# A change to a kernel

A Trainium2 kernel in raw Bass. Each change is traced through the code before it is run; then its result is given, and at the end why.

## The inputs

From the reference program:

~~~python
D_MODEL = 1024
BATCH = 1
SEQ = 512
DEPTH = 2
DEC_BATCH = 8
DEC_SEQ = 1
PAST_LEN = 1024
PAGE_SIZE = 128
HEAD_DIM = 64
A_HEADS = 4
A_KV_HEADS = 2
IDX_HEADS = 4
IDX_DIM = 64
TOPK_MAX = 256
B_HEADS = 4
C_HEADS = 4
D_HEADS = 4
D_GROUPS = 2
D_STATE = 128
D_CONV = 4
D_FF = 2816
FFN_CONV = 3
N_BRANCH = 4
ROPE_THETA = 10000.0
Q_BLOCK = 128
CHUNK = 128
EPS = 1e-6
NEG = -1e30
A_Q = A_HEADS * HEAD_DIM
A_KV = A_KV_HEADS * HEAD_DIM
A_IQ = IDX_HEADS * IDX_DIM
B_W = B_HEADS * HEAD_DIM
C_W = C_HEADS * HEAD_DIM
D_W = D_HEADS * HEAD_DIM
D_BC = D_GROUPS * D_STATE
D_CONV_CH = D_W + 2 * D_BC
IN_SPLITS = (A_Q, A_KV, A_KV, A_IQ, IDX_DIM, IDX_HEADS, B_W, B_W, B_W, C_W, C_W, C_W, C_HEADS, C_HEADS, C_W, D_W, D_CONV_CH, D_HEADS, N_BRANCH * D_MODEL)
IN_W = sum(IN_SPLITS)
kernel_name = 'hybrid_dsa_stickbreak_mlstm_ssd_convffn_step'
f32 = jnp.float32
~~~

The reference program's inputs, by name, type and shape:

~~~text
x_prompt: float32 [1, 512, 1024]
x_sample: float32 [8, 1, 1024]
cache_a_k: float32 [2, 80, 128, 2, 64]
cache_a_v: float32 [2, 80, 128, 2, 64]
cache_a_kidx: float32 [2, 80, 128, 64]
cache_b_k: float32 [2, 80, 128, 4, 64]
cache_b_v: float32 [2, 80, 128, 4, 64]
state_c_C: float32 [2, 8, 4, 64, 64]
state_c_n: float32 [2, 8, 4, 64]
state_c_m: float32 [2, 8, 4]
state_d_conv: float32 [2, 8, 3, 768]
state_d_ssm: float32 [2, 8, 4, 64, 128]
state_ffn_conv: float32 [2, 8, 2, 5632]
page_table: int32 [8, 8]
norm_mix_pre: float32 [2, 1024]
norm_mix_post: float32 [2, 1024]
w_in: float32 [2, 1024, 7760]
c_b_i: float32 [2, 4]
c_b_f: float32 [2, 4]
c_norm: float32 [2, 256]
d_conv_w: float32 [2, 4, 768]
d_conv_b: float32 [2, 768]
d_dt_bias: float32 [2, 4]
d_A_log: float32 [2, 4]
d_D: float32 [2, 4]
d_norm: float32 [2, 256]
w_br_a: float32 [2, 256, 1024]
w_br_b: float32 [2, 256, 1024]
w_br_c: float32 [2, 256, 1024]
w_br_d: float32 [2, 256, 1024]
w_out: float32 [2, 1024, 1024]
norm_ffn_pre: float32 [2, 1024]
norm_ffn_post: float32 [2, 1024]
ffn_up: float32 [2, 1024, 5632]
ffn_conv_w: float32 [2, 3, 5632]
ffn_conv_b: float32 [2, 5632]
ffn_down: float32 [2, 2816, 1024]
~~~

## The kernel

This version passes the check below. Parts that the changes do not touch are left out, as marked.

~~~python
import concourse.bass as bass
from concourse import mybir
from contextlib import ExitStack
L = 2
NPR = 512
NSM = 8
TOK = NPR + NSM
HALF = TOK // 2
DM = 1024
KD = DM // 128
DFF = 2816
JF = DFF // 128
NT = NPR // 128
PAGES = 8
PAST = 1024
POOL = 80
# ... lines 17 to 19 left out
RING = 4
SLOT = 8 * 128
# ... lines 22 to 26 left out
NPROJ = 29
IKD = 29
NF = 31
MERGED = 23
T_SM, T_AV, T_BV, T_CK, T_CV, T_XX, T_XB = -1, 0, 1, 3, 5, 7, 9
# ... lines 32 to 35 left out
NV = 268
# ... lines 37 to 48 left out
C_SIN = C_COS + TOK
NC_ = C_SIN + TOK
OFF = [0, 512, 896, 1152]
TRI_W = 1280
# ... lines 53 to 58 stand in the diff
        self.sem, self.per, self.n = sem, per, 0
    def nth(self, l, k):
        return self.sem, l * self.per + k + 1
    def all(self, l):
        return self.sem, (l + 1) * self.per
def trunk_kernel(nc, x_in, pages, consts, vecs, states, c_state, d_state, k_c, v_c,
# ... lines 65 to 73 left out
    with ctx:
        def sb(name, shape, dt=f32):
            return ctx.enter_context(nc.sbuf_tensor(name, shape, dt))
        signals = []
        def sig(name, per):
            s = Signal(ctx.enter_context(nc.semaphore(name)), per)
            signals.append((name, s))
            return s
# ... lines 82 to 87 stand in the diff
        WH = sb("WH", [128, 2, SLOT], f32r)
        WL = sb("WL", [128, 2, SLOT], f32r)
        T = sb("T", [128, 11 * NT * 128 - 4 * SLOT])
        R = sb("R", [128, RING, SLOT])
        S = sb("S", [128, 5, TOK])
        with nc.sbuf_tensor("B1", [128, TRI_W], f32) as B1, nc.sbuf_tensor("B2", [128, TRI_W], f32) as B2, \
                nc.sbuf_tensor("B3", [128, TRI_W], f32) as B3:
            pass
        XL = sb("XL", [128, KD, TOK], f32r)
        K = sb("K", [128, NC_])
        V = sb("V", [128, L, NV])
# ... lines 99 to 101 left out
        PT = sb("PT", [1, NSM * PAGES], mybir.dt.int32)
        DO = sb("DO", [128, 6, 11])
        FO = sb("FO", [128, 2 * JF, 10])
# ... lines 105 to 125 left out
        PS = ctx.enter_context(nc.psum_tensor("PS", [128, 8, 512], f32))
        def kc(col, n=128, p0=0, p1=128):
            return K[p0:p1, col:col + n]
        def pair(b):
            return PS[:, b:b + 2, 0:HALF]
        def halves(ap):
            return ap.rearrange("p (a t) -> p a t", a=2)
        def bblock(i, first=0):
            bank, col = ((4, 0), (5, 0), (6, 0), (6, 256))[i]
            return PS[:, bank, col + first:col + NPR - 128 * i]
        PTR = (B3[:, 512:1024], S[:, 4, 0:512])
        ident = kc(C_ID)
        eps = K[:, C_EPS:C_EPS + 1]
        one = K[:, C_ONE:C_ONE + 1]
        loaded = sig("inputs_loaded", 0)
        pt_loaded = sig("page_table_loaded", 0)
        st_loaded = sig("states_loaded", 3 * 16)
        slot_full = [sig(f"slot{i}_full", 0) for i in range(RING)]
        tile_used = sig("tile_used", NPROJ + 2 * NU + 40 + 8 + 44 + 22)
        xt_ready = sig("normalised_ready", 16)
# ... lines 146 to 153 stand in the diff
        sum_ready = sig("sum_of_squares_ready", 2)
        root_ready = sig("root_ready", 4)
        norm_out = sig("norm_applied", 32)
        proj_out = sig("projection_copied", NPROJ)
# ... lines 158 to 256 left out
        br_used = sig("branch_merged", 32)
        up_evac = sig("up_copied", 2 * JF)
        fcv = sig("ffn_conv_done", 2 * JF)
        gl_done = sig("gelu_done", JF)
        h_ready = sig("hidden_ready", JF)
        dn_done = sig("down_chunk_done", 8)
# ... lines 263 to 267 left out
        tiles_per = tile_used.per
        FIRST = {"K": CUT, "V": NPROJ + NU, "gate": NPROJ + 2 * NU, "out": NPROJ + 2 * NU + 40,
                 "up": NPROJ + 2 * NU + 48, "down": NPROJ + 2 * NU + 92}
        full_at, at = [], [0] * RING
        for l in range(L):
            for n in range(tiles_per):
                cache = CUT <= n < CUT + NU or FIRST["V"] <= n < FIRST["gate"]
                at[(l * tiles_per + n) % RING] += 32 if cache else 16
                full_at.append(at[(l * tiles_per + n) % RING])
        def slot(l, n):
            return R[:, (l * tiles_per + n) % RING, :]
        def proj(c):
            return c if c < CUT else c + NU
# ... lines 281 to 291 stand in the diff
            sp.dma_start(PT[:, :], pages).then_inc(pt_loaded.sem, 16)
            for dst, src in ((X[:, :, :], x_in), (K[:, :], consts), (V[:, :, :], vecs)):
                sp.dma_start(dst, src).then_inc(loaded.sem, 16)
            sp.wait_ge(pt_loaded.sem, 16)
            def room(l, n):
                m = l * tiles_per + n
                if m >= RING:
                    sp.wait_ge(tile_used.sem, m - RING + 1)
# ... lines 300 to 314 stand in the diff
                sp.dma_start(ST[:, :], states[l]).then_inc(st_loaded.sem, 16)
                sp.dma_start(CS[:, :, :, :], c_state[l]).then_inc(st_loaded.sem, 16)
# ... lines 317 to 326 stand in the diff
                    tile(l, FIRST["gate"] + 5 * d + 4, w_br[l, d], 1024)
                for d in range(KD):
                    tile(l, FIRST["out"] + d, w_out[l, d], 1024)
                for j in range(2 * JF):
                    tile(l, FIRST["up"] + j, w_up[l, j], 1024)
                for j in range(JF):
                    tile(l, FIRST["down"] + j, w_down[l, j], SLOT)
            sp.wait_ge(norm_out.sem, L * norm_out.per)
            sp.dma_start(y_out, X[:, :, :]).then_inc(stored.sem, 16)
            sp.wait_ge(stored.sem, N_STORES_UPTO[L])
        @block.tensor
# ... lines 338 to 365 stand in the diff
                    i = mm(PS[:, 4 + a, 0:HALF], kc(C_ONE), S[:, 2, a * HALF:(a + 1) * HALF], start=True, stop=True)
                i.then_inc(sum_ready.sem, 1)
            def norm_sum_chunks(l, j):
                for k in range(KD):
                    pe.wait_ge(*sq_ready.nth(l, 8 * j + k))
                    for a in range(2):
                        i = mm(PS[:, 4 + a, 0:HALF], kc(C_ONE), S[:, k % 2, a * HALF:(a + 1) * HALF],
                               start=k == 0, stop=k == KD - 1)
# ... lines 374 to 385 left out
            def cached_values(l, b):
                for u in range(UPS * b, UPS * b + UPS):
                    t = u - UPS * b
                    n = FIRST["V"] + u
                    pe.wait_ge(*full(l, n))
                    for jj in range(2):
                        j, v0 = 2 * t + jj, V_REC * jj
                        mm(PS[:, 3, 4 * b:4 * b + 4], slot(l, n)[:, v0:v0 + 128],
                           PA[:, 32 * j + 4 * b:32 * j + 4 * b + 4], start=j == 0, stop=j == 7,
                           skip_group_check=True)
                        for c in range(2):
                            o = 32 + 16 * c + 2 * b
                            ins = mm(PS[:, 3, o:o + 2], slot(l, n)[:, v0 + 128 + 128 * c:v0 + 256 + 128 * c],
                                     PA[:, 256 + 32 * j + 4 * b + 2 * c:256 + 32 * j + 4 * b + 2 * c + 2],
                                     start=False, stop=j == 7, skip_group_check=True)
                    ins.then_inc(tile_used.sem, 1)
            for l in range(L):
                norm_sum_chunks(l, 0)
# ... lines 404 to 410 stand in the diff
                    if i >= 2:
                        pe.wait_ge(*perm_used.nth(l, i - 2))
                    if i < 2:
                        pe.wait_ge(*root_ready.nth(l, 0))
                    for a in range(2):
                        if i < 5:
                            ins = mm(PS[:, 4 + 2 * (i % 2) + a, 0:HALF], kc(C_PERM),
                                     F[:, c, a * HALF:(a + 1) * HALF], start=True, stop=True)
                        else:
                            ins = mm(PS[:, 4 + 2 * (i % 2) + a, 0:HALF], kc((C_DUP1, C_DUP2)[i - 5], 128, 0, 64),
                                     F[0:64, c, a * HALF:(a + 1) * HALF], start=True, stop=True)
# ... lines 422 to 428 left out
                for u in range(NU):
                    b, t = divmod(u, UPS)
                    n = FIRST["K"] + u
                    pe.wait_ge(*full(l, n))
                    rec = slot(l, n).rearrange("p (j k c) -> p k j c", j=2, k=4)
                    bank, col = 4 + t // 2, 256 * (t % 2)
                    st = b == 0 and t % 2 == 0
                    end = b == NSM - 1
                    mm(PS[0:32, bank, col:col + 256], QI[:, b, :], rec[0:64, 3], start=st, stop=end,
                       skip_group_check=True)
                    mm(PS[32:64, bank, col:col + 256], QA[:, b, :], rec[:, 0], start=st, stop=end,
# ... lines 440 to 445 left out
                    for c in range(2):
                        ins = mm(PS[64:96, bank, col:col + 256], QB[:, c, b, :], rec[:, 1 + c],
                                 start=st and c == 0, stop=end and c == 1, skip_group_check=True)
                    ins.then_inc(tile_used.sem, 1)
                finish(mm(PS[0:32, 7, 0:8], K[64:68, C_AIW:C_AIW + 32], F[64:68, SM, NPR:TOK],
                          start=True, stop=True), sx_done)
                for c in range(CUT, NPROJ):
# ... lines 453 to 459 left out
                    elif c == CUT + 1:
                        for j in range(PAGES):
                            ins = nc.tensor.transpose(PS[:, 6, 32 * j:32 * j + 32], SF[64:96, 128 * j:128 * j + 128],
                                                      K[64:96, C_ID + 64:C_ID + 96])
                        finish(ins, sb_zt)
                    elif c == CUT + 4:
# ... lines 466 to 472 left out
                for bank, lo, hi in ((4, 0, 512), (5, 512, 1024), (7, 1024, 1025)):
                    ins = mm(PS[32:64, bank, 0:hi - lo], K[0:8, C_EB:C_EB + 32], T[0:8, lo:hi],
# ... lines 475 to 477 left out
                for j in range(PAGES):
                    nc.tensor.transpose(PS[:, 4, 32 * j:32 * j + 32], SF[32:64, 128 * j:128 * j + 128],
                                        K[32:64, C_ID + 32:C_ID + 64])
                finish(mm(PS[:, 7, 0:32], K[32:64, C_ONE:C_ONE + 128], DG[32:64, :], start=True, stop=True), sa_tr)
# ... lines 482 to 484 left out
                for i, (src, dst) in enumerate(TO_TM):
                    if i >= 4:
                        pe.wait_ge(*tm_ready.nth(l, i - 4))
                    pe.wait_ge(*(xbc_ready.nth(l, src - XX) if src >= XX else proj_out.nth(l, src)))
# ... lines 489 to 518 left out
                for s in range(8):
# ... lines 520 to 525 left out
                    bank = 2 * (s % 2)
# ... lines 527 to 545 left out
                for v in range(8):
# ... lines 547 to 576 left out
                    nb = 0 if v < 4 else c
# ... lines 578 to 608 left out
                for t in range(NT):
                    c, r0 = t // 2, 64 * (t % 2)
                    w = 128 * (t + 1)
                    for h in range(4):
# ... lines 613 to 615 left out
                        elif t:
# ... lines 617 to 673 left out
                pe.wait_ge(*xl_again.nth(l, 3))
                for d in range(KD):
                    nb = FIRST["gate"] + 5 * d + 4
                    for br, o in enumerate((AQ, BQ, CQ, DZ)):
# ... lines 678 to 684 stand in the diff
                        if q >= 2:
                            pe.wait_ge(*br_used.nth(l, q - 2))
                        for k in range(2):
                            for a in range(2):
                                ins = mm(PS[:, 4 + 2 * (q % 2) + a, 0:HALF],
# ... lines 690 to 723 stand in the diff
                                pe.wait_ge(*dn_done.nth(l, d))
                                pe.sem_inc(tile_used.sem, 1)
                        elif e == 7:
                            ins.then_inc(tile_used.sem, 1)
                norm_sum(l, 3)
        @block.scalar
        def _(act):
            A = nc.scalar.activation
            def do(ins, s=act_own):
                ins.then_inc(s.sem, 1)
                s.n += 1
                act.wait_ge(s.sem, s.n)
            stores = [0]
# ... lines 737 to 742 stand in the diff
                    if k >= 2:
# ... lines 744 to 755 stand in the diff
                    act.wait_ge(*xt_ready.nth(l, 8 * half + k))
                    do(A(XH[:, k, :], S[:, k % 2, :], ACT.Copy), xh_ready)
            def root(l, j):
                act.wait_ge(*(sum_ready.nth(l, j // 2) if j % 2 else sq_summed.nth(l, 4 * j + 7)))
                do(A(halves(S[:, 3, :]), pair(4), ACT.Sqrt, bias=eps, scale=1.0 / DM), root_ready)
            for l in range(L):
                if l == 0:
                    squares(l, 0, lambda k: None)
                    split(l, 0)
                    split(l, 1)
                else:
                    squares(l, 0, lambda k: act.wait_ge(*norm_out.nth(l - 1, 24 + k)))
                root(l, 0)
# ... lines 769 to 771 left out
                for c in range(NPROJ):
                    act.wait_ge(*tile_done(l, proj(c)))
                    if c + 2 < NPROJ and c + 2 not in (CUT, CUT + 1):
# ... lines 775 to 780 stand in the diff
                        do(A(wide(SF[0:32, 0:1024]), PS[0:32, 4:6, :], ACT.Relu))
                        do(A(SF[0:32, 1024:1025], PS[0:32, 6, 0:1], ACT.Relu))
                        do(A(wide(SF[32:64, 0:1024]), PS[32:64, 4:6, :], ACT.Copy))
                        do(A(SF[32:64, 1024:1025], PS[32:64, 6, 0:1], ACT.Copy))
                        do(A(wide(SF[64:96, 0:1024]), PS[64:96, 4:6, :], ACT.Copy), sb_zc)
                    elif c == CUT:
                        act.wait_ge(*sx_done.nth(l, 1))
                        do(A(wide(T[0:8, 0:1024]), PS[0:8, 4:6, :], ACT.Copy))
                        do(A(T[0:8, 1024:1025], PS[0:8, 7, 0:1], ACT.Copy), sx_score)
                    elif c == CUT + 1:
                        act.wait_ge(*sb_zt.nth(l, 0))
                        do(A(S[:, 3, 0:256], PS[:, 6, 0:256], ACT.Copy))
# ... lines 793 to 795 left out
                    elif c == CUT + 6:
# ... lines 797 to 802 left out
                do(A(PA[:, 0:256], PS[:, 4, 0:256], ACT.Copy), sa_trc)
                if l:
                    act.wait_ge(stored.sem, N_STORES_UPTO[l - 1])
                for c in range(7):
                    if c < 6:
                        if c >= 2:
                            pass
                        else:
                            act.wait_ge(*rope_done.nth(l, 5))
                        do(A(S[:, c % 2, :], F[:, XX + c, :], ACT.Identity,
                             bias=V[:, l, V_DCB + c:V_DCB + c + 1],
                             scale=V[:, l, V_DCW + 4 * c + 3:V_DCW + 4 * c + 4]), cv_init)
                    if c >= 1:
                        act.wait_ge(*cv_done.nth(l, c - 1))
                        do(A(DO[:, c - 1, :], F[:, XX + c - 1, NPR - 3:TOK], ACT.Copy), cv_saved)
                        do(A(F[:, XX + c - 1, :], S[:, (c - 1) % 2, :], ACT.Silu), xbc_ready)
                for i, (src, dst) in enumerate(TO_TM):
                    act.wait_ge(*tm_done.nth(l, i))
                    src_t = PS[:, 4 + i % 4, :].rearrange("p (t c) -> p t c", c=128)
                    if dst == T_SM:
                        do(A(SMT[:, :, 48:64], src_t[:, :, 64:80], ACT.Copy), tm_ready)
                    else:
                        do(A(TM[:, dst, :, :], src_t, ACT.Copy), tm_ready)
# ... lines 826 to 829 left out
                do(A(NEGA[:, 4:8], V[:, l, V_AL:V_AL + 4], ACT.Exp), sm_ln)
                act.wait_ge(*sm_tr.nth(l, 0))
                do(A(SROW[0:96, :], PS[0:96, 5, :], ACT.Copy), sm_row)
                act.wait_ge(*sm_g.nth(l, 0))
                do(A(SROW[0:4, :], SROW[0:4, :], ACT.Copy, scale=-1.0))
                do(A(ML[:, :], MR[:, NPR - 1:NPR], ACT.Copy))
# ... lines 836 to 850 left out
                do(A(SS[:, 17, 0:2], V[:, l, V_SAL:V_SAL + 2], ACT.Exp), r_ln)
# ... lines 852 to 871 left out
                for v in range(8):
                    if v < 7:
                        decays(v + 1)
                    if v in (1, 3):
# ... lines 876 to 879 left out
                        do(A(S[:, 2, :], S[:, 1, :], ACT.Square), c_sq)
                        act.wait_ge(*c_sum.nth(l, c))
                        do(A(halves(S[:, 3, :]), pair(2), ACT.Sqrt, bias=eps, scale=1.0 / HD), c_root)
                for c in range(2):
                    act.wait_ge(*d_y.nth(l, c))
                    do(A(S[:, 2 + c, :], S[:, c, :], ACT.Square), d_sq)
                act.wait_ge(*d_sum.nth(l, 0))
                do(A(halves(S[:, 4, :]), pair(2), ACT.Sqrt, bias=eps, scale=1.0 / 256), d_root)
                do(A(PST[:, :], PS[:, 7, 0:386], ACT.Copy), pst_done)
# ... lines 889 to 897 left out
                for t in range(NT):
# ... lines 899 to 913 left out
                    if t % 2:
                        act.wait_ge(*pv_done.nth(l, t))
                        do(A(F[:, BQ + t // 2, 0:NPR], PS[:, 7, :], ACT.Copy), b_out)
# ... lines 917 to 920 left out
                    for h in range(4):
# ... lines 922 to 925 left out
                        do(A(PTR[h % 2][:, 0:w], PS[:, h % 2, 0:w], ACT.Copy), at_trc)
                    act.wait_ge(*at_pv.nth(l, 4 * t + 3))
                    do(A(F[:, AQ:AQ + 2, 128 * t:128 * t + 128],
# ... lines 929 to 934 stand in the diff
                        split(l, NPROJ + q + 2)
# ... lines 936 to 958 stand in the diff
                for j in range(JF):
                    for g in range(2):
# ... lines 961 to 968 stand in the diff
                            act.wait_ge(*norm_out.nth(l, 23))
                        do(A(halves(S[:, g, :]), pair(2 * (m % 4)), ACT.Copy))
                        do(A(FO[:, ch, :], S[:, g, NPR - 2:TOK], ACT.Copy))
                        if j:
                            act.wait_ge(*h_ready.nth(l, j - 1))
                        do(A(halves(S[:, 2 + g, :]), pair(2 * (m % 4)), ACT.Identity,
                             bias=V[:, l, V_FCB + ch:V_FCB + ch + 1],
                             scale=V[:, l, V_FCW + 3 * ch + 2:V_FCW + 3 * ch + 3]), up_evac)
                    act.wait_ge(*fcv.nth(l, 2 * j + 1))
# ... lines 978 to 984 stand in the diff
            def do(ins, s=dve_own):
                ins.then_inc(s.sem, 1)
                s.n += 1
                dve.wait_ge(s.sem, s.n)
            def tt(out, a, b, op, s=dve_own):
                do(v_.tensor_tensor(out, a, b, op), s)
            def stt(out, a, sc, b, o0, o1, s=dve_own):
                do(v_.scalar_tensor_tensor(out, a, sc, b, o0, o1), s)
            def ts(out, a, s1, s2, o0, o1, s=dve_own):
                do(v_.tensor_scalar(out, a, s1, s2, o0, o1), s)
# ... lines 995 to 1015 stand in the diff
                dve.wait_ge(*root_ready.nth(l, j))
                do(v_.reciprocal(RB[:, :], S[:, 3, :]))
                def rest(k):
                    dve.wait_ge(*xh_ready.nth(l, 4 * j + k))
                    tt(XL[:, k, :], S[:, k % 2, :], XH[:, k, :].bitcast(f32), ALU.subtract, norm_out)
                for k in range(KD):
                    if k >= 2:
                        rest(k - 2)
                    stt(S[:, k % 2, :], X[:, k, :], V[:, l, col + k:col + k + 1], RB[:, :], ALU.mult, ALU.mult,
                        xt_ready)
# ... lines 1026 to 1032 stand in the diff
                    stt(S[:, 4, :], F[:, out + k, :], V[:, l, col + k:col + k + 1], S[:, 3, :], ALU.mult, ALU.mult)
                    tt(X[:, k, :], X[:, k, :], S[:, 4, :], ALU.add, norm_out)
            for l in range(L):
                def vc(col, n=1, p0=0, p1=128):
                    return V[p0:p1, l, col:col + n]
                pre_norm(l, 0, V_NPRE)
                if l == 0:
                    split(l, 0)
                    split(l, 1)
                def rotate(i):
                    dve.wait_ge(*perm_done.nth(l, i))
                    if i < 5:
                        c = [AQ, AQ + 1, AK, IQ, IQ + 1][i]
                        tt(S[:, 0, :], F[:, c, :], kc(C_COS, TOK), ALU.mult)
                        tt(halves(S[:, 1, :]), pair(4 + 2 * (i % 2)), halves(kc(C_SIN, TOK)), ALU.mult, perm_used)
                        tt(F[:, c, :], S[:, 0, :], S[:, 1, :], ALU.add, rope_done)
                    elif i == 5:
                        tt(halves(S[:, 0, :]), pair(6), halves(kc(C_COS, TOK)), ALU.mult, perm_used)
                    else:
                        tt(halves(S[:, 1, :]), pair(4), halves(kc(C_SIN, TOK)), ALU.mult, perm_used)
                        tt(F[:, IKD, :], S[:, 0, :], S[:, 1, :], ALU.add, rope_done)
                for m in range(CUT):
                    if m >= 2:
                        split(l, m)
# ... lines 1057 to 1065 left out
                for h in range(4):
                    r0 = 64 * (h % 2)
                    do(v_.tensor_copy(place(QI[:, :, :], h), F[r0:r0 + 64, IQ + h // 2, NPR:TOK]))
                    do(v_.tensor_copy(place(QB[r0:r0 + 64, h // 2, :, :], h), F[r0:r0 + 64, BQ + h // 2, NPR:TOK]))
                    r0 = 64 * (h // 2)
                    do(v_.tensor_copy(place(QA[r0:r0 + 64, :, :], h), F[r0:r0 + 64, AQ + h % 2, NPR:TOK]),
                       q_pad if h == 3 else dve_own)
                split(l, CUT)
                split(l, CUT + 1)
                dve.wait_ge(*sx_done.nth(l, 0))
                stt(IWW[:, :], PS[0:32, 7, 0:8], 1.0 / 16, K[0:32, C_EM:C_EM + 8], ALU.mult, ALU.mult, sx_iw)
                dve.wait_ge(*sx_score.nth(l, 0))
                m = CUT + 2
                for k in range(TOPK_S // 8):
                    if k % 2 == 0 and m < NPROJ:
                        split(l, m)
# ... lines 1082 to 1090 left out
                while m < NPROJ:
                    split(l, m)
# ... lines 1093 to 1185 left out
                for s in range(8):
                    dve.wait_ge(*r_bc.nth(l, s))
                    bank = 2 * (s % 2)
# ... lines 1189 to 1215 left out
                for v in range(8):
# ... lines 1217 to 1225 left out
                    if v in (1, 3):
# ... lines 1227 to 1230 left out
                        do(v_.tensor_copy(S[:, 1, NPR:TOK], SS[:, 1, 8 * c:8 * c + 8]))
# ... lines 1232 to 1238 left out
                for c in range(2):
                    do(v_.tensor_copy(S[:, 4, NPR:TOK], SS[:, 2, 8 * c:8 * c + 8]))
# ... lines 1241 to 1278 left out
                dve.wait_ge(*tile_done(l, FIRST["V"] + NU - 1))
                tt(OS[:, :], OS[:, :], PS[:, 3, 0:32], ALU.add)
                for h in range(4):
                    r0 = 64 * (h // 2)
                    do(v_.tensor_copy(F[r0:r0 + 64, AQ + h % 2, NPR:TOK], OS[r0:r0 + 64, h:32:4]))
                for h in range(4):
                    r0, c = 64 * (h % 2), h // 2
                    do(v_.tensor_copy(F[r0:r0 + 64, BQ + c, NPR:TOK], PS[r0:r0 + 64, 3, 32 + 16 * c + h % 2:48 + 16 * c:2]),
                       sa_out if h == 3 else dve_own)
                dve.wait_ge(*at_pv.nth(l, 15))
                for k in range(4, KD):
                    stt(S[:, k % 2, :], X[:, k, :], V[:, l, V_NPRE + k:V_NPRE + k + 1], RB[:, :], ALU.mult, ALU.mult)
                    tt(XL[:, k, :], S[:, k % 2, :], XH[:, k, :].bitcast(f32), ALU.subtract, xl_again)
# ... lines 1292 to 1300 stand in the diff
                        dve.wait_ge(*(tile_done(l, FIRST["gate"] + 5 * d + 4) if br == 3
                                      else br_done.nth(l, 3 * d + br)))
                        p = pair(4 + 2 * (q % 2))
                        if br == 0:
                            tt(halves(F[:, MERGED + d, :]), halves(S[:, q % 4, :]), p, ALU.mult, br_used)
# ... lines 1306 to 1318 stand in the diff
                            w = vc(V_FCW + 3 * ch + k)
                            d = 2 - k
                            stt(y[:, d:NPR], u[:, 0:NPR - d], w, y[:, d:NPR], ALU.mult, ALU.add)
                            o = S_FC + 16 * ch + 8 * k
                            stt(y[:, NPR:TOK], ST[:, o:o + 8], w, y[:, NPR:TOK], ALU.mult, ALU.add,
# ... lines 1324 to 1329 stand in the diff
            g_ = nc.gpsimd
            def do(ins, s=pool_own):
                ins.then_inc(s.sem, 1)
                s.n += 1
                pool.wait_ge(s.sem, s.n)
# ... lines 1335 to 1339 left out
            for l in range(L):
# ... lines 1341 to 1345 left out
                for s in range(8):
# ... lines 1347 to 1349 left out
                    id8 = K[0:8, C_ID:C_ID + 8]
# ... lines 1351 to 1361 left out
                for v in range(8):
# ... lines 1363 to 1368 left out
                    src = TM[:, T_CV + c, :, r0:r0 + 64] if v < 4 else TM[:, T_XX + c, :, r0:r0 + 64]
                    for i in range(NT):
                        last = OFF[i] + NPR - 128 * i - 1
                        do(g_.tensor_copy(U4[:, v % 2, i:i + 1], E[:, last:last + 1]))
                    for i in range(NT):
                        do(g_.tensor_scalar(VU[:, v % 2, i, :], src[:, i, :], U4[:, v % 2, i:i + 1], None, ALU.mult),
# ... lines 1375 to 1387 left out
                for k in range(4):
                    rest = T[:, 0:TOK]
                    do(g_.tensor_scalar(rest, X[:, k, :], V[:, l, V_NPRE + k:V_NPRE + k + 1], None, ALU.mult))
                    do(g_.tensor_tensor(rest, rest, RB[:, :], ALU.mult))
                    do(g_.tensor_tensor(XL[:, k, :], rest, XH[:, k, :].bitcast(f32), ALU.subtract), xl_first)
# ... lines 1393 to 1397 left out
def kernel(**inputs):
# ... lines 1399 to 1404 left out
    arr["x"] = x.T.reshape(KD, 128, TOK).transpose(1, 0, 2)
# ... lines 1406 to 1419 left out
    def tiles(m, kk, nn):
        return m.reshape(L, kk, 128, nn, 128).transpose(0, 3, 2, 1, 4).reshape(L, nn, 128, kk * 128)
    arr["w_proj"] = tiles(wp, KD, NPROJ)
    wg = tiles(w[:, :, o_g:], KD, 32).reshape(L, 4, 8, 128, 1024).transpose(0, 2, 1, 3, 4)
    arr["w_gate"] = wg.reshape(L, 32, 128, 1024)
    ra = np.concatenate([64 * h + r(64) for h in (0, 2, 1, 3)])
    brs = [tiles(m, 2, KD) for m in (g["w_br_a"][:, ra], g["w_br_b"], g["w_br_c"], g["w_br_d"])]
    arr["w_br"] = np.concatenate(brs, 3)
# ... lines 1428 to 1434 stand in the diff
    def bcast(v):
        return np.broadcast_to(v[:, None, :], (L, 128, v.shape[1]))
    def heads(v):
        return np.repeat(v.reshape(L, 2, 2), 64, 2).transpose(0, 2, 1)
# ... lines 1439 to 1456 left out
    ka = g["cache_a_k"].reshape(L, POOL, 128, 128).transpose(0, 1, 3, 2)
    kb = g["cache_b_k"].reshape(L, POOL, 128, 2, 128).transpose(3, 0, 1, 4, 2)
    arr["k_c"] = np.concatenate([ka, kb[0], kb[1], np.concatenate([ki, np.zeros_like(ki)], 2)], 3)
    arr["v_c"] = np.concatenate([g["cache_a_v"].reshape(L, POOL, 128, 128),
                                 g["cache_b_v"].reshape(L, POOL, 128, 256)], 3)
# ... lines 1462 to 1473 left out
    for h in range(4):
        k_[[h, 32 + h], C_SEL + 128 * h:C_SEL + 128 * h + 128] = 1
        k_[h, C_SELP + 128 * (h // 2) + 64 * (h % 2):C_SELP + 128 * (h // 2) + 64 * (h % 2) + 64] = 1
        for what in range(3):
            col = C_SELS + 128 * (2 * what + h // 2) + 64 * (h % 2)
            k_[64 + 4 * (what + 1) + h, col:col + 64] = 1
# ... lines 1480 to 1487 left out
    pos = np.concatenate([r(NPR), np.full(NSM, PAST)]).astype(np.float32)
    ang = (inv[i % 32][:, None] * pos[None]).astype(np.float32)
    k_[:, C_COS:C_COS + TOK] = np.cos(ang)
    k_[:, C_SIN:C_SIN + TOK] = np.sin(ang) * np.where(i % 64 < 32, -1.0, 1.0)[:, None]
# ... lines 1492 to 1497 left out
    shapes = {"y_o": (128, KD, TOK), "ka_o": (L, 128, TOK), "va_o": (L, 128, TOK), "ki_o": (L, 64, TOK),
              "kb_o": (L, 128, 2, TOK), "vb_o": (L, 128, 2, TOK), "pc_o": (L, 128, 128), "pn_o": (L, 128, 2),
# ... lines 1500 to 1503 left out
    trunk_kernel(nc, *[dram(n) for n in ("x", "pages", "consts", "vecs", "states", "c_state", "d_state",
                                         "k_c", "v_c", "w_proj", "w_gate", "w_br", "w_out", "w_up", "w_down")],
# ... lines 1506 to 1538 left out
~~~

## The check

Each version is built for the chip and then run in the instruction-level simulator with its race detector on. The run must end, and the outputs must be finite and agree with the reference within bounds. A version can fail by a data race, a semaphore race, a deadlock, NaN or inf, wrong values, a read of memory that it has not written, or a refusal by the build. The simulator fills memory that was never written with NaN and refuses most reads of bytes that still belong to an earlier tile.

## Change 1, to the kernel above

~~~diff
--- before.py
+++ after.py
@@ -53,6 +53,11 @@
 K_REC, V_REC = 512, 384
 UPS = PAGES // 2
 NU = NSM * UPS
+NSPLIT = NPROJ + 32 + 8 + 44 + 22
+S_OUT, S_UP, S_DOWN = NPROJ + 32, NPROJ + 40, NPROJ + 84
+HI_OF = [15, 16, 17, 18, 19, 20, 9, 10]
+K_ORDER = [16, 17, 18, 19, 20] + list(range(16)) + [21]
+DOWN_END = [(JF * d + JF - 1) // 8 for d in range(KD)]
 CUT = 12
 class Signal:
     def __init__(self, sem, per):
@@ -82,6 +87,8 @@
         X = sb("X", [128, KD, TOK])
         XH = sb("XH", [128, KD, TOK], f32r)
         RB = sb("RB", [128, TOK])
+        with nc.sbuf_tensor("FR", [128, NF, TOK], f32r) as FR:
+            pass
         F = sb("F", [128, NF, TOK])
         with nc.sbuf_tensor("TM", [128, 11, NT, 128], f32) as TM:
             pass
@@ -146,8 +153,12 @@
         xh_ready = sig("leading_part_ready", 16)
         xl_first = sig("first_chunks_rest_part_ready_again", 4)
         xl_again = sig("rest_part_ready_again", 4)
-        w_hi = sig("weight_leading_part_ready", 105)
-        w_lo = sig("weight_rest_part_ready", 105)
+        w_hi = sig("weight_leading_part_ready", NSPLIT)
+        w_lo = sig("weight_rest_part_ready", NSPLIT)
+        mg_hi = sig("merged_leading_part_ready", KD)
+        mg_lo = sig("merged_rest_part_ready", KD)
+        hd_hi = sig("hidden_leading_part_ready", 2 * KD)
+        hd_lo = sig("hidden_rest_part_ready", 2 * KD)
         sq_ready = sig("squares_ready", 32)
         sq_added = sig("squares_added", 16)
         sq_summed = sig("squares_summed_by_pe", 16)
@@ -281,11 +292,20 @@
         def tile_done(l, n):
             return tile_used.nth(l, n)
         SPLIT = ([proj(c) for c in range(NPROJ)] + [FIRST["gate"] + 5 * (q // 4) + q % 4 for q in range(32)]
-                 + [FIRST["up"] + j for j in range(2 * JF)])
+                 + [FIRST["out"] + d for d in range(KD)] + [FIRST["up"] + j for j in range(2 * JF)]
+                 + [FIRST["down"] + t for t in range(JF)])
         split_no = {n: m for m, n in enumerate(SPLIT)}
         def full(l, n):
             m = l * tiles_per + n
             return slot_full[m % RING].sem, full_at[m]
+        def by_act(u):
+            return u >= RING and u % 2 == 1
+        def cached(eng, l, n, u, rec, src):
+            eng.wait_ge(tile_used.sem, l * tiles_per + n - RING + 1)
+            for j in range(2):
+                pg = eng.value_load(PT[0:1, 2 * u + j:2 * u + j + 1], min_val=0, max_val=POOL - 1)
+                eng.dma_start(slot(l, n)[:, rec * j:rec * (j + 1)],
+                              src[l, bass.ds(pg, 1)].rearrange("o p c -> (o p) c")).then_inc(full(l, n)[0], 16)
         block = ctx.enter_context(nc.Block())
         @block.sync
         def _(sp):
@@ -300,15 +320,6 @@
             def tile(l, n, src, width):
                 room(l, n)
                 sp.dma_start(slot(l, n)[:, 0:width], src).then_inc(full(l, n)[0], 16)
-            def cached(l, what, rec, src):
-                for u in range(NU):
-                    n = FIRST[what] + u
-                    room(l, n)
-                    for j in range(2):
-                        pg = sp.value_load(PT[0:1, 2 * u + j:2 * u + j + 1], min_val=0, max_val=POOL - 1)
-                        sp.dma_start(slot(l, n)[:, rec * j:rec * (j + 1)],
-                                     src[l, bass.ds(pg, 1)].rearrange("o p c -> (o p) c"))\
-                          .then_inc(full(l, n)[0], 16)
             for l in range(L):
                 if l:
                     sp.wait_ge(stored.sem, N_STORES_UPTO[l - 1])
@@ -317,10 +328,13 @@
                 sp.dma_start(HS[:, :, :, :], d_state[l]).then_inc(st_loaded.sem, 16)
                 for c in range(CUT):
                     tile(l, proj(c), w_proj[l, c], 1024)
-                cached(l, "K", K_REC, k_c)
+                for u in range(NU):
+                    if not by_act(u):
+                        cached(sp, l, FIRST["K"] + u, u, K_REC, k_c)
                 for c in range(CUT, NPROJ):
                     tile(l, proj(c), w_proj[l, c], 1024)
-                cached(l, "V", V_REC, v_c)
+                for u in range(NU):
+                    cached(sp, l, FIRST["V"] + u, u, V_REC, v_c)
                 for d in range(KD):
                     for br in range(4):
                         tile(l, FIRST["gate"] + 5 * d + br, w_gate[l, 4 * d + br], 1024)
@@ -338,28 +352,26 @@
         def _(pe):
             pe.wait_ge(loaded.sem, 48)
             mm = nc.tensor.matmul
-            def dense(l, n, bank, rhs, blocks, first, last):
-                pe.wait_ge(*full(l, n))
-                w = slot(l, n)
-                for k, r in enumerate(blocks):
+            def block_split(w, k, hi, lo, bank, first, last):
+                for p, x in ((WH, hi), (WH, lo), (WL, hi)):
                     for a in range(2):
-                        i = mm(PS[:, bank + a, 0:HALF], w[:, k * 128:(k + 1) * 128],
-                               rhs(r)[:, a * HALF:(a + 1) * HALF],
-                               start=first and k == 0, stop=last and k == len(blocks) - 1)
+                        i = mm(PS[:, bank + a, 0:HALF], p[:, w, k * 128:(k + 1) * 128],
+                               x[:, a * HALF:(a + 1) * HALF], start=first and p is WH and x is hi,
+                               stop=last and p is WL)
                 return i
-            def dense_split(l, n, bank, norm=None):
+            def dense_split(l, n, bank, chunk, before=lambda k: None):
                 m = split_no[n]
                 pe.wait_ge(*w_hi.nth(l, m))
                 pe.wait_ge(*w_lo.nth(l, m))
                 for k in range(KD):
-                    if norm is not None:
-                        pe.wait_ge(*norm_out.nth(l, norm + k))
-                    for w, x in ((WH, XH), (WH, XL), (WL, XH)):
-                        for a in range(2):
-                            i = mm(PS[:, bank + a, 0:HALF], w[:, m % 2, k * 128:(k + 1) * 128],
-                                   x[:, k, a * HALF:(a + 1) * HALF], start=k == 0 and w is WH and x is XH,
-                                   stop=k == KD - 1 and w is WL)
+                    before(k)
+                    hi, lo = chunk(k)
+                    i = block_split(m % 2, k, hi, lo, bank, k == 0, k == KD - 1)
                 i.then_inc(tile_used.sem, 1)
+            def x_parts(k):
+                return XH[:, k, :], XL[:, k, :]
+            def normed(l, j):
+                return lambda k: pe.wait_ge(*norm_out.nth(l, 8 * j + k))
             def norm_sum(l, j):
                 pe.wait_ge(*sq_added.nth(l, 8 * (j // 2) + 7))
                 for a in range(2):
@@ -404,7 +416,7 @@
                 def project(c):
                     if c >= 2:
                         pe.wait_ge(*proj_out.nth(l, c - 2))
-                    dense_split(l, proj(c), 2 * (c % 2), 0 if c == 0 else None)
+                    dense_split(l, proj(c), 2 * (c % 2), x_parts, *[normed(l, 0)] * (c == 0))
                 def partner(i):
                     c = [AQ, AQ + 1, AK, IQ, IQ + 1, SM, SM][i]
                     pe.wait_ge(*proj_out.nth(l, c))
@@ -678,7 +690,7 @@
                         q = 4 * d + br
                         if q >= 2:
                             pe.wait_ge(*g_sig.nth(l, q - 2))
-                        dense_split(l, nb - 4 + br, 2 * (q % 2))
+                        dense_split(l, nb - 4 + br, 2 * (q % 2), x_parts)
                     pe.wait_ge(*full(l, nb))
                     for br, o in enumerate((AQ, BQ, CQ, DZ)):
                         q = 4 * d + br
@@ -690,34 +702,48 @@
                                          slot(l, nb)[:, 256 * br + 128 * k:256 * br + 128 * k + 128],
                                          F[:, o + k, a * HALF:(a + 1) * HALF], start=k == 0, stop=k == 1)
                         finish(ins, tile_used if br == 3 else br_done)
-                pe.wait_ge(*br_used.nth(l, 31))
+                def merged(k):
+                    pe.wait_ge(*mg_hi.nth(l, k))
+                    pe.wait_ge(*mg_lo.nth(l, k))
                 for d in range(KD):
                     if d >= 2:
                         pe.wait_ge(*sq_ready.nth(l, 8 + d - 2))
                     else:
                         pe.wait_ge(*g_sig.nth(l, 30 + d))
-                    dense(l, FIRST["out"] + d, 2 * (d % 2), lambda r: F[:, MERGED + r, :], range(KD), True, True)\
-                        .then_inc(tile_used.sem, 1)
+                    dense_split(l, FIRST["out"] + d, 2 * (d % 2),
+                                lambda k: (FR[:, HI_OF[k], :], FR[:, MERGED + k, :]), *[merged] * (d == 0))
                 norm_sum(l, 1)
                 norm_sum_chunks(l, 2)
                 for j in range(2 * JF):
                     if j >= 4:
                         pe.wait_ge(*up_evac.nth(l, j - 4))
-                    dense_split(l, FIRST["up"] + j, 2 * (j % 4), 16 if j == 0 else None)
+                    dense_split(l, FIRST["up"] + j, 2 * (j % 4), x_parts, *[normed(l, 2)] * (j == 0))
                 for d in range(KD):
                     if d >= 2:
                         pe.wait_ge(*sq_ready.nth(l, 24 + d - 2))
                     else:
-                        pe.wait_ge(*up_evac.nth(l, 2 * JF - 1))
-                        pe.wait_ge(*h_ready.nth(l, JF - 1))
+                        pe.wait_ge(*up_evac.nth(l, 2 * JF - 4 + d))
                     for k in range(JF):
                         t, e = divmod(JF * d + k, 8)
                         n = FIRST["down"] + t
+                        m = S_DOWN + t
+                        q, bank = K_ORDER[k], 2 * (d % 2)
                         if e == 0 or k == 0:
                             pe.wait_ge(*full(l, n))
-                        for a in range(2):
-                            ins = mm(PS[:, 2 * (d % 2) + a, 0:HALF], slot(l, n)[:, 128 * e:128 * e + 128],
-                                     F[:, k, a * HALF:(a + 1) * HALF], start=k == 0, stop=k == JF - 1)
+                            pe.wait_ge(*w_hi.nth(l, m))
+                            pe.wait_ge(*w_lo.nth(l, m))
+                        if d == 0:
+                            pe.wait_ge(*h_ready.nth(l, q))
+                        if q < 2 * KD:
+                            if d == 0:
+                                pe.wait_ge(*hd_hi.nth(l, q))
+                                pe.wait_ge(*hd_lo.nth(l, q))
+                            ins = block_split(m % 2, e, (XH, XL)[q // KD][:, q % KD, :], FR[:, q, :], bank, False,
+                                              False)
+                        else:
+                            for a in range(2):
+                                ins = mm(PS[:, bank + a, 0:HALF], slot(l, n)[:, 128 * e:128 * e + 128],
+                                         F[:, q, a * HALF:(a + 1) * HALF], start=k == 0, stop=k == JF - 1)
                         if k == JF - 1:
                             ins.then_inc(dn_done.sem, 1)
                             if e == 7:
@@ -737,6 +763,7 @@
             def store(dst, src):
                 act.dma_start(dst, src).then_inc(stored.sem, 16)
             act.wait_ge(loaded.sem, 48)
+            act.wait_ge(pt_loaded.sem, 16)
             def squares(l, j, before):
                 for k in range(KD):
                     before(k)
@@ -744,12 +771,12 @@
                         act.wait_ge(*sq_summed.nth(l, 8 * (j // 2) + k - 2))
                     do(A(S[:, k % 2, :], X[:, k, :], ACT.Square), sq_ready)
             def split(l, m):
-                if m < 105:
+                if m < NSPLIT:
                     act.wait_ge(*full(l, SPLIT[m]))
                     if m >= 2:
                         act.wait_ge(*tile_done(l, SPLIT[m - 2]))
                     elif l:
-                        act.wait_ge(*tile_done(l - 1, SPLIT[103 + m]))
+                        act.wait_ge(*tile_done(l - 1, SPLIT[NSPLIT - 2 + m]))
                     do(A(WH[:, m % 2, :], slot(l, SPLIT[m]), ACT.Copy), w_hi)
             def leading(l, half):
                 for k in range(KD):
@@ -775,6 +802,9 @@
                         split(l, c + 2)
                     do(A(halves(F[:, c, :]), pair(2 * (c % 2)), ACT.Copy), proj_out)
                     if c == CUT - 1:
+                        for u in range(NU):
+                            if by_act(u):
+                                cached(act, l, FIRST["K"] + u, u, K_REC, k_c)
                         split(l, CUT)
                         split(l, CUT + 1)
                         act.wait_ge(*sx_done.nth(l, 0))
@@ -929,6 +959,9 @@
                          PS[:, 2, 0:256].rearrange("p (c q) -> p c q", c=2), ACT.Copy), a_out)
                 split(l, NPROJ)
                 split(l, NPROJ + 1)
+                def merged_leading(k):
+                    act.wait_ge(*br_used.nth(l, 4 * k + 3))
+                    do(A(FR[:, HI_OF[k], :], F[:, MERGED + k, :], ACT.Copy), mg_hi)
                 for q in range(32):
                     act.wait_ge(*tile_done(l, FIRST["gate"] + 5 * (q // 4) + q % 4))
                     if q + 2 < 32:
@@ -936,23 +969,23 @@
                     if q >= 4:
                         act.wait_ge(*br_used.nth(l, q - 4))
                     do(A(halves(S[:, q % 4, :]), pair(2 * (q % 2)), ACT.Sigmoid), g_sig)
-                def evac(l, j, done, out):
-                    for d in range(KD):
-                        if d == KD - 1:
-                            for m in range(2):
-                                if j == 1:
-                                    split(l, 61 + m)
-                                elif l + 1 < L:
-                                    split(l + 1, m)
-                        act.wait_ge(*done(d))
-                        do(A(halves(F[:, out + d, :]), pair(2 * (d % 2)), ACT.Copy))
-                        if d >= 2:
-                            act.wait_ge(*sq_added.nth(l, 8 * (j // 2) + d - 2))
-                        else:
-                            act.wait_ge(*(br_used.nth(l, 31) if j == 1 else h_ready.nth(l, JF - 1)))
-                        do(A(halves(S[:, d % 2, :]), pair(2 * (d % 2)), ACT.Square), sq_ready)
-                    root(l, j)
-                evac(l, 1, lambda d: tile_done(l, FIRST["out"] + d), 0)
+                    if q % 4 == 1 and q > 4:
+                        merged_leading(q // 4 - 1)
+                split(l, S_OUT)
+                split(l, S_OUT + 1)
+                merged_leading(KD - 1)
+                def evac(l, j, d, out):
+                    do(A(halves(F[:, out + d, :]), pair(2 * (d % 2)), ACT.Copy))
+                    if d >= 2:
+                        act.wait_ge(*sq_added.nth(l, 8 * (j // 2) + d - 2))
+                    else:
+                        act.wait_ge(*(br_used.nth(l, 31) if j == 1 else h_ready.nth(l, JF - 1)))
+                    do(A(halves(S[:, d % 2, :]), pair(2 * (d % 2)), ACT.Square), sq_ready)
+                for d in range(KD):
+                    act.wait_ge(*tile_done(l, FIRST["out"] + d))
+                    split(l, S_OUT + d + 2)
+                    evac(l, 1, d, 0)
+                root(l, 1)
                 squares(l, 2, lambda k: act.wait_ge(*norm_out.nth(l, 8 + k)))
                 root(l, 2)
                 leading(l, 1)
@@ -961,8 +994,7 @@
                         m = 2 * j + g
                         ch = g * JF + j
                         act.wait_ge(*tile_done(l, FIRST["up"] + m))
-                        if m + 2 < 2 * JF:
-                            split(l, 61 + m + 2)
+                        split(l, S_UP + m + 2)
                         if m >= 2:
                             act.wait_ge(*fcv.nth(l, m - 2))
                         else:
@@ -978,7 +1010,19 @@
                     do(A(S[:, 4, :], S[:, 3, :], ACT.Gelu_apprx_tanh), gl_done)
                 store(fconv_o[l], FO[:, :, :])
                 store(fconv_s_o[l], ST[:, S_FC:S_FC + 4 * JF * 8])
-                evac(l, 3, lambda d: dn_done.nth(l, d), JF)
+                for k in range(2 * KD):
+                    act.wait_ge(*tile_done(l, FIRST["up"] + 2 * JF - 1))
+                    do(A((XH, XL)[k // KD][:, k % KD, :], F[:, k, :], ACT.Copy), hd_hi)
+                for t in range(JF):
+                    for d in range(KD):
+                        if DOWN_END[d] == t:
+                            act.wait_ge(*dn_done.nth(l, d))
+                            evac(l, 3, d, JF)
+                    if t + 2 < JF:
+                        split(l, S_DOWN + t + 2)
+                    elif l + 1 < L:
+                        split(l + 1, t + 2 - JF)
+                root(l, 3)
         @block.vector
         def _(dve):
             v_ = nc.vector
@@ -995,21 +1039,14 @@
             for t in (QI, QA, RT):
                 do(v_.memset(t[:], 0.0))
             dve.wait_ge(loaded.sem, 48)
-            def add_squares(l, j):
-                for k in range(KD):
-                    if k == KD - 1:
-                        for m in range(2):
-                            if j == 1:
-                                split(l, 61 + m)
-                            elif l + 1 < L:
-                                split(l + 1, m)
+            def add_squares(l, j, k):
                     dve.wait_ge(*sq_ready.nth(l, 8 * j + k))
                     if k == 0:
                         do(v_.tensor_copy(S[:, 2, :], S[:, 0, :]), sq_added)
                     else:
                         tt(S[:, 2, :], S[:, 2, :], S[:, k % 2, :], ALU.add, sq_added)
             def split(l, m):
-                if m < 105:
+                if m < NSPLIT:
                     dve.wait_ge(*w_hi.nth(l, m))
                     tt(WL[:, m % 2, :], slot(l, SPLIT[m]), WH[:, m % 2, :].bitcast(f32), ALU.subtract, w_lo)
             def pre_norm(l, j, col):
@@ -1026,7 +1063,19 @@
                 rest(6)
                 rest(7)
             def post_norm(l, j, col, out):
-                add_squares(l, j)
+                if j == 1:
+                    for k in range(KD):
+                        split(l, S_OUT + k + 2)
+                        add_squares(l, j, k)
+                else:
+                    for t in range(JF):
+                        for k in range(KD):
+                            if DOWN_END[k] == t:
+                                add_squares(l, j, k)
+                        if t + 2 < JF:
+                            split(l, S_DOWN + t + 2)
+                        elif l + 1 < L:
+                            split(l + 1, t + 2 - JF)
                 dve.wait_ge(*root_ready.nth(l, j))
                 do(v_.reciprocal(S[:, 3, :], S[:, 3, :]))
                 for k in range(KD):
@@ -1292,9 +1341,14 @@
                 dve.wait_ge(stored.sem, N_STORES_MID[l])
                 split(l, NPROJ)
                 split(l, NPROJ + 1)
+                def merged_rest(k):
+                    dve.wait_ge(*mg_hi.nth(l, k))
+                    tt(FR[:, MERGED + k, :], F[:, MERGED + k, :], FR[:, HI_OF[k], :].bitcast(f32), ALU.subtract, mg_lo)
                 for d in range(KD):
-                    for m in range(4 * d + 2, min(4 * d + 6, 32)):
+                    for m in range(4 * d + 2, 4 * d + 6):
                         split(l, NPROJ + m)
+                        if m == 4 * d + 3 and d:
+                            merged_rest(d - 1)
                     for br in range(4):
                         q = 4 * d + br
                         dve.wait_ge(*g_sig.nth(l, q))
@@ -1306,13 +1360,13 @@
                         else:
                             tt(halves(S[:, 4, :]), halves(S[:, q % 4, :]), p, ALU.mult)
                             tt(F[:, MERGED + d, :], F[:, MERGED + d, :], S[:, 4, :], ALU.add, br_used)
+                merged_rest(KD - 1)
                 post_norm(l, 1, V_NPOST, 0)
                 pre_norm(l, 2, V_FPRE)
                 for j in range(JF):
                     for g in range(2):
                         m, ch = 2 * j + g, g * JF + j
-                        if m + 2 < 2 * JF:
-                            split(l, 61 + m + 2)
+                        split(l, S_UP + m + 2)
                         dve.wait_ge(*up_evac.nth(l, m))
                         u, y = S[:, g, :], S[:, 2 + g, :]
                         for k in range(2):
@@ -1324,6 +1378,9 @@
                                 fcv if k == 1 else dve_own)
                     dve.wait_ge(*gl_done.nth(l, j))
                     tt(F[:, j, :], S[:, 2, :], S[:, 4, :], ALU.mult, h_ready)
+                for k in range(2 * KD):
+                    dve.wait_ge(*hd_hi.nth(l, k))
+                    tt(FR[:, k, :], F[:, k, :], (XH, XL)[k // KD][:, k % KD, :].bitcast(f32), ALU.subtract, hd_lo)
                 post_norm(l, 3, V_FPOST, JF)
         @block.gpsimd
         def _(pool):
@@ -1428,7 +1485,7 @@
     arr["w_out"] = tiles(g["w_out"], KD, KD)
     up = tiles(g["ffn_up"], KD, 2 * JF).reshape(L, 2, JF, 128, 1024).transpose(0, 2, 1, 3, 4)
     arr["w_up"] = up.reshape(L, 2 * JF, 128, 1024)
-    dn = tiles(g["ffn_down"], JF, KD).reshape(L, KD, 128, JF, 128).transpose(0, 1, 3, 2, 4)
+    dn = tiles(g["ffn_down"], JF, KD).reshape(L, KD, 128, JF, 128).transpose(0, 1, 3, 2, 4)[:, :, K_ORDER]
     arr["w_down"] = dn.reshape(L, JF, 8, 128, 128).transpose(0, 1, 3, 2, 4).reshape(L, JF, 128, SLOT)
     def fm(v, n):
         return v.reshape(L, n, 128).transpose(0, 2, 1)
~~~

### Trace

1. The diff in order.
- Constants: NSPLIT = 29+32+8+44+22 = 135, S_OUT = 61, S_UP = 69, S_DOWN = 113, plus HI_OF, K_ORDER (5+16+1 = 22 entries) and DOWN_END.
- FR: an f32r view placed where F then goes, of the same size.
- Signals: w_hi/w_lo per = 135; new mg_hi/mg_lo and hd_hi/hd_lo.
- SPLIT gains the 8 out and 22 down tiles. `cached` is shared, and the odd K-cache units from u=5 move to the ACT queue.
- PE: block_split, dense_split with a chunk function, a split out projection and a split down projection.
- ACT: page table wait, split bounds, cached issue, merged_leading, a new evac loop, and hidden leading parts into XH/XL.
- DVE: add_squares per chunk, merged_rest, hidden rest parts into FR, a new post_norm loop.
- Host: the down blocks are permuted by K_ORDER.

2. Cache loads on two queues. Can a slot's count be met by the wrong load? Each `cached` waits `tile_used >= l*tiles_per+n-RING+1`, so the previous occupant, whose full count PE or, for a split tile, ACT already awaited, is finished. The next load of that slot waits for this one's use. Only one tile per slot semaphore is in flight. The ACT loop ends at u=31, waiting for unit 27. PE needs only earlier loads and the query operands for that, and the even units come from SP. ACT also waits `pt_loaded` before its value_load. Closed.

3. Merged parts. At d=1, DVE does splits 6 and 7, then `merged_rest(0)`, which waits mg_hi(0). ACT does split 7 at q=5, Sigmoid 5, then `merged_leading(0)`, which needs br_used(3), given in d=0. At d=7, DVE splits reach S_OUT and S_OUT+1 before its branch loop. ACT reaches them after q=31, whose Sigmoid needs br_used(27) from d=6. Tile out 0 needs gate 29 released and out 1 needs gate 30. No cycle. The values of AQ, BQ, CQ and DZ are left out, so whether HI_OF avoids them cannot be settled here. The out evacuation writes chunks 0..7, disjoint from 9, 10, 15..20 and 23..30.

4. Out loop. ACT at d waits for out d, does split S_OUT+d+2, then evacuates; DVE does split S_OUT+k+2, then the add, in the same order. At d=6,7 the splits are up 0 and 1. PE out d+2 waits sq_ready(8+d). The orders agree.

5. Hidden parts. Does ACT overwrite XH/XL while up tiles are read? It waits tile_done of up 43; PE matmuls complete in order, so all earlier readers are finished. F[:, 0..15] are final, since ACT already awaited h_ready(20). DVE writes FR[:, k] in place after hd_hi(k), and PE at d=0 waits for h_ready, hd_hi and hd_lo of q. Start flag: k=0 has q=16, the else branch, start=True; k=21 has q=21, stop=True. The host permutation puts block K_ORDER[k] at position k. Values match.

6. Down banks. d=0 uses banks 0,1, last used by up 40, and d=1 uses banks 2,3, last used by up 41. The waits are up_evac 2*22-4+d = 40, 41. Later d waits sq_ready(24+d-2). Clean.

7. Down order. DOWN_END = 2,5,8,10,13,16,19,21. At t=2 ACT waits dn_done(0), evacuates, then split S_DOWN+4 waits for down tile 2. PE finishes tile 2 with the first two blocks of d=1, which need only up_evac(41) and the d=1 operands. d=2 starts in tile 5 and needs sq_ready(24), given at t=2. DVE follows the same order. No deadlock.

8. WH/WL slots inside one layer. `WH[:, m % 2, :]` is written after `tile_done(l, SPLIT[m - 2])`, the same-parity predecessor. For down tile 19 (m=132) and tile 21 (m=134), the slot is 0; for tile 20 (m=133), it is 1. At t=19 ACT does split 134, waiting for m=132's tile. Correct.

9. The layer boundary. Does the wait name the last reader of the slot? The line is `act.wait_ge(*tile_done(l - 1, SPLIT[NSPLIT - 2 + m]))`. For l=1, m=0 it gives SPLIT[133], down tile 20, read from slot 1. The write goes to WH[:, 0, :], whose last reader is m=134, down tile 21. Because 135 is odd, the parity flips between layers, and the wait is one tile short.

10. Is another wait covering it? ACT reaches this split at t=20 (t+2-JF = 0). No DOWN_END equals 20, so no dn_done wait comes there; dn_done(7) is awaited only at t=21. The source tile, `full(1, proj(0))`, needs `room`: tile_used for down tile 18. SP's layer-start waits concern `stored` and loads, and the printed one names N_STORES_UPTO[0], whose value is left out. The last layer-0 stores printed before the down stage are the fconv ones, issued by ACT before it. No printed ACT or SP line orders the write after tile 21.

11. What PE does then. After tile 20 is released, PE runs t=21: flat indices 168..175, d=7, k=14..21, q=9..15 and 21. For k=14..20, block_split reads `WH[:, 0, ...]` and `WL[:, 0, ...]`: 42 matmuls. Nothing makes PE precede ACT's copy into WH[:, 0, :]. DVE's split(1, 0) waits only w_hi of layer 1, m=0, and rewrites WL[:, 0, :] under the same reads. The old form had 105, also odd, with the same offset, but its boundary splits came at d=7 of the down evacuation, when PE had long finished the up tiles and the down matmuls did not read WH. That cover is gone.

12. Split m=1 of layer 1 waits SPLIT[134], the very last tile, and writes slot 1; that is over-strict but safe.

13. Ranking. The write of WH[:, 0, :] and WL[:, 0, :] during down tile 21 of layer 0 lacks any ordering with PE's reads, and the schedule makes them meet. Wrong values could follow, but a race detector should report the unordered access first. No earlier deadlock, bank conflict or build refusal was found. The forecast is a data race at the change from layer 0 to layer 1.

Verdict before the run: it fails with a data race (chance of passing: 5 in 100).

### Result

The version failed with a data race.

~~~text
RaceCondition: Single-core race (core 0)
WRITE(WH) without proper synchronization with prior op READ(WH) which is DVE instruction #981, but this WRITE is only synchronized with DVE instructions through #979.
Prior Instruction I-27485 : DVE TensorTensor wait:S[weight_leading_part_ready]>=135 out=[dt.float32r@WL_set:[[2048, 128], [1, 1024]]] in=[dt.float32@R_set+2048:[[4096, 128], [1, 1024]], dt.float32@WH_set:[[2048, 128], [1, 1024]]] op=AluOpType.subtract  update:S[weight_rest_part_ready]++1
Current Instruction I-22510 : ACT Activation wait:S[tile_used]>=206 out=[dt.float32r@WH_set:[[2048, 128], [1, 1024]]] in=[dt.float32@R_set+3072:[[4096, 128], [1, 1024]], 0, 1, 0] func=ActivationFunctionType.Copy  update:S[weight_leading_part_ready]++1
~~~

## Trying a fix

Step 9 found it. `tile_used` >= 206 is down tile 20; the earlier read, DVE's split 134 (`weight_leading_part_ready` >= 135), belongs to tile 21 in the same half of `WH`. `NSPLIT - 1 - m` is to replace the index, giving 134 for m=0 and 133 for m=1.

~~~diff
--- before.py
+++ after.py
@@ -777,5 +777,5 @@
                         act.wait_ge(*tile_done(l, SPLIT[m - 2]))
                     elif l:
-                        act.wait_ge(*tile_done(l - 1, SPLIT[NSPLIT - 2 + m]))
+                        act.wait_ge(*tile_done(l - 1, SPLIT[NSPLIT - 1 - m]))
                     do(A(WH[:, m % 2, :], slot(l, SPLIT[m]), ACT.Copy), w_hi)
             def leading(l, half):
~~~

The copy now waits for 207. PE releases tile 21 after its reads, which follow `w_lo` 134, so DVE's read and PE's reads all precede the rewrite of `WH` and `WL`. Tile 21 needs nothing ACT issues after t=19, so no deadlock arises. The main risk is a second fault behind the first, for instance a left-out branch chunk that `HI_OF` overwrites; a pass is likely. Chance of passing: 84 in 100.

The patched version passed the check.

The run confirms that waiting for 207 closes the race at the layer boundary and that no deadlock or other fault showed; the patched version was not run on a chip. It cures the fault with exact order, m=0 behind SPLIT[134] and m=1 behind SPLIT[133]. It gives up the overlap of layer 1's first split with down tile 21. The printed code shows no other place to mend.

## Why change 1 failed

A half may be rewritten only after its last user, so the boundary wait, or some other wait on the way, must put the rewrite after that user; this rule is the code's own. In the kernel before the change 105 was odd too, but its boundary splits came after `dn_done` for d=6, and down read no WH or WL. The result on a chip could be wrong: the engines run independently, and the Trainium skill's page "Trainium Architecture — The Big Picture" calls unsynchronised concurrent access to the same memory a real hazard.

The trace in hindsight. Step 9 decided it, with step 10, which showed that no printed wait covers the gap. Step 11 named PE's later reads of WH and WL, and DVE's rewrite of WL. The message names an earlier reader in the same gap, DVE's own read of WH in split(0, 134), which the trace did not list; it does not report the PE pair.

Step 3's "Tile out 0 needs gate 29 released and out 1 needs gate 30" holds for the loads, by `room`; ACT's splits wait one gate further: m=61 waits for SPLIT[59], gate 30, and m=62 for SPLIT[60], gate 31. No cycle follows from that. Step 3's doubt over AQ, BQ, CQ and DZ and step 10's over N_STORES_UPTO rested on left-out lines. The first result settles the second, since no such wait ordered the pair, and the patched version's pass showed no fault from the first.

To carry over. When a change extends a double-buffered sequence that restarts its index each layer, check the parity of the count per layer, and that the boundary wait, or another wait before the write, comes after every earlier use of the half being written, including the read by the engine that derives the second part from it.
